# A change to a kernel

A Trainium2 kernel in raw Bass. Each change is traced through the code before it is run; then its result is given, and at the end why.

## The inputs

From the reference program:

~~~python
D_MODEL = 1024
BATCH = 1
SEQ = 256
DEPTH = 2
HEAD_DIM = 64
N_HEADS = D_MODEL // HEAD_DIM
D_FF = 4 * D_MODEL
DECAY_LORA = 64
AAA_LORA = 64
GATE_LORA = 160
N_SHIFT_MIX = 6
BLOCK_Q = 128
N_A_LAYERS = DEPTH // 2
N_B_LAYERS = DEPTH - N_A_LAYERS
NORM_EPS = 1e-6
GN_EPS = 64e-5
N_MIXERS = 2
NEG = -1e30
D_FF_2 = 4 * D_MODEL
RET_HEADS = 4
RET_DK = D_MODEL // RET_HEADS
RET_DV = 2 * RET_DK
RET_CHUNK = 128
RET_THETA = 10000.0
RET_IN = 2 * RET_HEADS * RET_DK + 2 * RET_HEADS * RET_DV
MOBA_HEADS = 8
MOBA_DH = D_MODEL // MOBA_HEADS
MOBA_BLOCK = 256
MOBA_TOPK = 3
MOBA_QCHUNK = 8
ROPE_THETA = 500000.0
ROPE_DIM = MOBA_DH // 4
MOBA_IN = 3 * MOBA_HEADS * MOBA_DH
_drawn_inputs = setup_inputs
def setup_inputs(seed=0):
    out = dict(first_inputs(seed))
    for name, value in second_inputs(seed + 1).items():
        if name != "x":
            out[name + "_2"] = value
    return out
def setup_inputs(seed=0):
    import zlib
    import numpy as np
    out = dict(_drawn_inputs(seed))
    spreads = {}
    factors = {'rwkv_w1': 8.0,
     'rwkv_w2': 8.0,
     'rwkv_a0': 2.977,
     'rwkv_a1': 3.052,
     'rwkv_a2': 3.171,
     'rwkv_k_k': 4.025,
     'rwkv_lnx_w': 2.787,
     'rwkv_lnx_b': 5.155,
     'kv_norm_g': 2.99,
     'k_norm_g': 5.84,
     'attn_norm_g': 5.918,
     'q_norm_g': 6.089,
     'ln_mlp_post_1_2': 2.787,
     'ln_mix_post_1_2': 2.904}
    for name, (base, spread) in spreads.items():
        noise = np.random.default_rng([zlib.crc32(name.encode()), seed]).standard_normal(out[name].shape)
        drawn = base * np.exp(spread * noise) if base else spread * noise
        out[name] = __import__('jax').numpy.asarray(drawn.astype(out[name].dtype))
    for name, factor in factors.items():
        out[name] = (out[name] * factor).astype(out[name].dtype)
    return out
~~~

## The kernel

This version passes the check below. Parts that the changes do not touch are left out, as marked.

~~~python
from contextlib import ExitStack
import numpy as np
import concourse.bass as bass
from concourse import mybir
F32 = mybir.dt.float32
F32R = mybir.dt.float32r
ACT = mybir.ActivationFunctionType
ALU = mybir.AluOpType
AXX = mybir.AxisListType.X
P = 128
D = 1024
T = 256
FF = 4096
MT = T // P
KT = D // P
RAW_RING, SPLIT_RING = 4, 2
UK, UN = 4, 512
NH = 16
HD = 64
LORA, GATE = 64, 160
RET_H, RET_DV = 4, 512
# ... lines 22 to 50 left out
U0, CHUNK0, READ_COUNT, UNITS = plan()
# ... lines 52 to 55 left out
TURNS = [("rwkv", "rwkv_norm_g", 8, True, 0), ("rwo", None, 8, False, 0), ("mlp0", "mlp_norm_g0", 8, True, 0),
# ... lines 57 to 61 left out
def turn_counts():
    turned, split, normed, b, s, n = [], [], [], 0, 0, 0
    for name, _, kt, norm, _ in TURNS:
# ... lines 65 to 67 left out
        b += kt // 2 if name != "attn" else 0
        s += kt // 2 if name != "rwkv" else 0
        n += 1 if norm else 0
    return turned, split, normed
# ... lines 72 to 78 stand in the diff
    f = np.float32
    i = np.arange(P)
# ... lines 81 to 98 stand in the diff
    h = np.arange(RET_H, dtype=f)
    lg = np.log(1.0 - 2.0 ** (-5.0 - h.astype(np.float64)))
    t = np.arange(T)
# ... lines 102 to 109 left out
    c["rope_cos"] = np.concatenate([np.cos(a2), np.cos(a2)], 0).astype(f)
    c["rope_sin"] = np.concatenate([-np.sin(a2), np.sin(a2)], 0).astype(f)
    perm = np.zeros((P, ROPE), f)
    j = np.arange(ROPE)
# ... lines 114 to 120 stand in the diff
            return ctx.enter_context(nc.sbuf_tensor(name, shape, dt))
        def sem(name):
            return ctx.enter_context(nc.semaphore(name))
        X = sb("X", [P, MT, D])
        raw = sb("raw", [P, RAW_RING, UK, UN])
# ... lines 126 to 130 left out
        keep = {n: sb(f"c_{n}", list(a[n].shape)) for n in CONST_KEEP if n != "causal"}
        ident = keep["ident"]
# ... lines 133 to 138 left out
        psum = [ctx.enter_context(nc.psum_tensor(f"bank{i}", [P, 512], F32)) for i in range(8)]
        def at(off, *dims):
            n = int(np.prod(dims))
            assert off + n <= NA, (off, dims)
            v = arena[:, off:off + n]
            names = "abcd"[:len(dims)]
            if len(dims) == 1:
                return v
            return v.rearrange(f"p ({' '.join(names)}) -> p {' '.join(names)}", **dict(zip(names, dims)))
        def gain(name, k):
            i = VECS.index(name)
            return vecs[:, i, k:k + 1]
# ... lines 151 to 160 left out
        state_scale = small[:, 64:72]
# ... lines 162 to 170 left out
        rT, kT, V, G = at(14592, KT, T), at(16640, KT, T), at(18688, MT, D), at(20736, MT, D)
        tw, ta, sga, sgb = at(22784, T), at(23040, T), at(23296, T), at(23552, T)
        k16 = kT.rearrange("p k (c t) -> p (k c) t", c=2)
        sT, aT, lwT = at(0, KT, T), at(2080, KT, T), at(4128, KT, T)
        LW = P + 1
        Lx = at(6176, KT * 2, LW)
        E1, E2 = at(8240, KT * 2, LW), at(0, KT * 2, LW)
        kkT, sqT, rn = at(10496, KT, T), at(12544, KT, T), at(22784, T)
# ... lines 179 to 190 stand in the diff
        LNROW = raw[:, 3].rearrange("p (i k) n -> p i (k n)", i=2)
        ones, mids = at(24064, P), small[:, 104:120].unsqueeze(2)
# ... lines 193 to 215 left out
        hi_done, lo_done, unit_used = sem("hi_done"), sem("lo_done"), sem("unit_used")
        acc_read = {"act": sem("acc_read_act"), "dve": sem("acc_read_dve")}
# ... lines 218 to 225 left out
        turned, turned_hi, turned_lo, hT_ready = sem("turned"), sem("turned_hi"), sem("turned_lo"), sem("hT_ready")
        residual, eps_ready = sem("residual"), sem("eps_ready")
        row_ready, half_done = sem("row_ready"), sem("half_done")
        pss_done, pms_done, psd_done, ptmp_done = (sem(n) for n in (
            "pss_done", "pms_done", "psd_done", "ptmp_done"))
        up_done, up_low, up_sum, square_done, h_hi, h_lo = (sem(n) for n in (
            "up_done", "up_low", "up_sum", "square_done", "h_hi", "h_lo"))
        dve_step, pool_step = sem("dve_step"), sem("pool_step")
        first_mixed, first_hi, first_lo, mixed, mix_hi, mix_lo, lora1, lora1_act, lora2, lora2_read = (sem(n) for n in (
            "first_mixed", "first_hi", "first_lo", "mixed", "mix_hi", "mix_lo", "lora1", "lora1_act", "lora2", "lora2_read"))
        lw_ready, centred, exps_ready, sq_ready, sums_ready, sums_ms, sums_sd, rn_ready, rn_spread, spread_read = (
            sem(n) for n in ("lw_ready", "centred", "exps_ready", "sq_ready", "sums_ready", "sums_ms", "sums_sd",
# ... lines 238 to 251 stand in the diff
            "f_prod", "f_z", "f_abs", "f_ln", "negc_ready", "zeroed", "bias_in"))
        logits, masked, maxed, expd, e_turned, pt_ready, av_prod, att_out = (sem(n) for n in (
            "logits", "masked", "maxed", "expd", "e_turned", "pt_ready", "av_prod", "att_out"))
        rope_swapped, rope_cos, roped = sem("rope_swapped"), sem("rope_cos"), sem("roped")
        rotated, scores, decayed, ret_prod, ret_ss, ret_ms, ret_sd, ret_out = (sem(n) for n in (
# ... lines 257 to 261 left out
        def _(sp):
# ... lines 263 to 300 left out
        def _(act):
# ... lines 302 to 307 left out
            def hi_upto(n):
                while done[0] < min(n, UNITS):
                    hi_unit(done[0])
                    done[0] += 1
# ... lines 312 to 334 left out
            def turn_hi(name, banks=None):
                i = TI[name]
                _, g, kt, _, half = TURNS[i]
                for b in banks or range(kt // 2):
# ... lines 339 to 341 left out
                    src = bank_kt(turn_bank(name, b))
# ... lines 343 to 364 left out
            def by_token(dst, func=ACT.Copy):
                return lambda n, j, b: act.activation(dst[:, j, n * UN:(n + 1) * UN], b[:, :], func,
                                                      scale=norm_rstd[:, j:j + 1])
# ... lines 368 to 491 left out
            act.activation(E1, Lx, ACT.Exp).then_inc(exps_ready, 1)
            act.activation(E2, Lx, ACT.Exp, scale=-1.0).then_inc(exps_ready, 1)
            act.activation(state_scale, state_scale, ACT.Exp).then_inc(scale_ready, 1)
            act.wait_ge(prepared, 1)
            head_squares(0, kkT)
            read_chunk("v", 1, by_token_plain(V))
            for b in range(4):
                act.wait_ge(lora2, 8 + b + 1)
                act.activation(G[:, b // 2, (b % 2) * UN:(b % 2 + 1) * UN], psum[4 + b][:, :], ACT.Copy)\
                    .then_inc(lora2_read, 1)
# ... lines 502 to 507 stand in the diff
                act.wait_ge(y_centred, r + 1)
# ... lines 509 to 542 stand in the diff
            hi_upto(U0["rwo"] + 4 + 1)
            turn_hi("mlp0", (0, 1))
            hi_upto(U0["rwo"] + 4 + 2)
            turn_hi("mlp0", (2, 3))
# ... lines 547 to 643 left out
        def _(dve):
            done = [0]
            steps = [0]
            def step(ins):
                steps[0] += 1
                ins.then_inc(dve_step, 1)
                dve.wait_ge(dve_step, steps[0])
# ... lines 651 to 782 left out
            def att_norm(a0, g, dh, O):
# ... lines 784 to 789 left out
                src = psum[6 + g % 2][:, :].rearrange("p (h m d) -> p m h d", h=per, m=MT)
# ... lines 791 to 888 left out
            dve.scalar_tensor_tensor(kT, sqT, 1.0, kT, ALU.add, ALU.mult).then_inc(prepared, 1)
            lo_upto(11)
            for b in range(4):
# ... lines 892 to 894 left out
                ins.then_inc(spread_read, 1)
            dve.wait_ge(spread_read, 4)
            lo_upto(12)
            dve.wait_ge(exps_ready, 2)
            kk16 = kkT.rearrange("p k (c t) -> p (k c) t", c=2)
            r16 = rT.rearrange("p k (c t) -> p (k c) t", c=2)
# ... lines 901 to 920 stand in the diff
                if part == 0:
                    dve.wait_ge(y_ready, 2 * r + 2)
                    step(dve.tensor_reduce(gn_mean, y, AXX, ALU.add))
                    step(dve.tensor_scalar(gn_mean, gn_mean, 1.0 / HD, None, ALU.mult))
                elif part == 1:
                    dve.tensor_tensor(y, y, gn_mean.unsqueeze(2).broadcast_to((P, 8, HD)), ALU.subtract)\
                        .then_inc(y_centred, 1)
                elif part == 2:
                    dve.wait_ge(y_squared, r + 1)
                    step(dve.tensor_reduce(gn_var, YQ.rearrange("p (h d) -> p h d", h=8), AXX, ALU.add))
                    dve.tensor_scalar(gn_var, gn_var, 1.0 / HD, GN_EPS, ALU.mult, ALU.add).then_inc(gn_ms, 1)
                elif part == 3:
                    dve.wait_ge(gn_sd, r + 1)
                    step(dve.reciprocal(gn_var, gn_var))
                    step(dve.tensor_tensor(y, y, gn_var.unsqueeze(2).broadcast_to((P, 8, HD)), ALU.mult))
                elif part == 4:
                    dve.wait_ge(gate_ready, r + 1)
                    step(dve.tensor_tensor(y2, y2, G[:, r // 2, (r % 2) * UN:(r % 2 + 1) * UN], ALU.mult))
# ... lines 939 to 997 stand in the diff
            for part in range(3, 6):
                group_norm(3, part)
            turn_lo("rwo", (2, 3))
# ... lines 1001 to 1059 left out
            for i, (name, dst) in enumerate((("rq", rQ), ("rk", rK))):
                for n in range(2):
# ... lines 1062 to 1065 left out
                    for j in range(2):
                        h, s = 2 * n + j, j
                        src = bank_kt((g % 2) * 2 + j)
# ... lines 1069 to 1160 left out
        def _(pool):
            pool.wait_ge(const_in, 16 * (len(CONST_KEEP) - 2))
            pool.wait_ge(lora2, 12)
            pool.dma_start(SPREAD.rearrange("p k f -> p (k f)"), a["head_spread"]).then_inc(spread_in, 16)
# ... lines 1165 to 1170 stand in the diff
                v3 = v.rearrange("p (h d) -> p h d", h=8)
                bs = bonus[:, c * NH + (r % 2) * 8:c * NH + (r % 2) * 8 + 8]
                pool.wait_ge(y_prod, 2 * r + 2)
                if c == 0:
                    pool.wait_ge(state_prod, 2 * r + 2)
                pool.tensor_tensor(v3, v3, bs.unsqueeze(2).broadcast_to((P, 8, HD)), ALU.mult).then_inc(pool_step, 1)
                pool.wait_ge(pool_step, n + 1)
                pool.tensor_tensor(v, v, LNROW[:, 1, cols], ALU.add).then_inc(pool_step, 1)
                pool.wait_ge(pool_step, n + 2)
# ... lines 1180 to 1192 stand in the diff
            pool.wait_ge(h_lo, 4 * MLP_STEPS)
            pool.dma_start(wf.rearrange("p k n -> p (k n)"), a["wf"]).then_inc(fox_in, 16)
            pool.dma_start(fbias[0:NH, :], a["f_bias"]).then_inc(fox_in, 16)
            pool.dma_start(fCAUSAL, a["causal"]).then_inc(fox_in, 16)
            pool.dma_start(SPREAD.rearrange("p k f -> p (k f)"), a["head_spread"]).then_inc(spread_in, 16)
            pool.memset(fKP, 0.0).then_inc(zeroed, 1)
            pool.wait_ge(spread_read, 12)
# ... lines 1200 to 1219 left out
        def _(pe):
# ... lines 1221 to 1261 left out
            def chunk(name, n, form, half=0, kts=KT, ready=None, mid=None, by_rows=False):
# ... lines 1263 to 1307 left out
            def mlp(i, after):
                b, name, t0 = U0[f"mlp{i}"], f"mlp{i}", 4 * MLP_STEPS * i
                def up(u, j, kg):
                    pe.wait_ge(lo_done, u + 1)
                    for f in range(UK):
                        t = 4 * j + f
                        bank = psum[up_bank(t)]
# ... lines 1315 to 1461 left out
            pe.wait_ge(const_in, 16 * (len(CONST_KEEP) - 2))
            head_sums(0, KKSQ)
# ... lines 1464 to 1509 stand in the diff
                            ins = pe.matmul(psum[7][:, 16 * cq + 2 * p:16 * cq + 2 * p + 2],
# ... lines 1511 to 1579 stand in the diff
            turn("rwo", Y, (0, 1))
# ... lines 1581 to 1590 left out
            chunk("fq", 0, "feature", 1, ready=lambda b: pe.wait_ge(turned_lo, SPLIT0[TI["fo"]]))
# ... lines 1592 to 1696 left out
def laid_out(i):
# ... lines 1698 to 1707 left out
    rows = {"lnx_w": f["rwkv_lnx_w"][0], "lnx_b": f["rwkv_lnx_b"][0]}
# ... lines 1709 to 1715 left out
    cols = np.arange(D).reshape(RET_H, P, 2).transpose(0, 2, 1).reshape(-1)
    ret, mo = f["w_in_0_2"], f["w_in_1_2"]
# ... lines 1718 to 1739 left out
~~~

## The check

Each version is built for the chip and then run in the instruction-level simulator with its race detector on. The run must end, and the outputs must be finite and agree with the reference within bounds. A version can fail by a data race, a semaphore race, a deadlock, NaN or inf, wrong values, a read of memory that it has not written, or a refusal by the build. The simulator fills memory that was never written with NaN and refuses most reads of bytes that still belong to an earlier tile.

## Change 1, to the kernel above

~~~diff
--- before.py
+++ after.py
@@ -72,7 +72,7 @@
 TURNED0, SPLIT0, NORM0 = turn_counts()
 RESIDUALS = {"rwkv": 0, "mlp0": 4, "kv": 8, "mlp1": 12, "ret": 16, "mlp2": 20, "moba": 24, "mlp3": 28}
 ROOTS = {"rwkv": 0, "kv": 1, "ret": 2, "moba": 3}
-FEEDS = ("mlp0", "kv", "attn", "mlp1", "ret", "mlp2", "moba", "mlp3")
+FEEDS = ("rwo", "mlp0", "kv", "attn", "mlp1", "ret", "mlp2", "moba", "mlp3")
 def turn_bank(name, b):
     return (6, 7, 4, 5)[b] if name in FEEDS else 4 + b % 4
 def constants():
@@ -81,18 +81,18 @@
     c = {"ident": np.eye(P, dtype=f)}
     strict = (i[:, None] < i[None, :]).astype(f)
     incl = (i[:, None] <= i[None, :]).astype(f)
-    c["pair_masks"] = np.concatenate([strict, incl, strict, incl], 1)
+    c["pair_masks"] = np.concatenate([strict, incl, incl], 1)
+    j = np.arange(HD)
     lm = []
-    for m in (1, 2, 4, 8, 16, 32, 64):
-        b = i // m
+    for m in (1, 2, 4, 8, 16, 32):
+        b = j // m
         lm.append(((b[:, None] % 2 == 1) & (b[None, :] == b[:, None] - 1)).astype(f))
-    c["first_mask"] = -lm[0].T
-    c["level_masks"] = np.concatenate(lm[1:], 1)
+    half = [strict[0:HD, 0:HD], -lm[0].T, -lm[0], np.eye(HD, dtype=f)] + lm[1:]
+    c["scan_masks"] = np.tile(np.concatenate(half, 1), (2, 1))
     c["head_window"] = np.zeros((P, 142), f)
     c["head_window"][i, 14 + i // HD] = 1.0
     c["head_spread"] = (i[:, None] == np.arange(D)[None, :] // HD).astype(f)
     c["head_blocks"] = (i[:, None] // HD == i[None, :] // HD).astype(f)
-    c["head_halves"] = np.stack([(i // HD == 0), (i // HD == 1)], 1).astype(f)
     c["ones_row"] = np.ones((1, KT * T), f)
     causal = np.where(i[:, None] >= i[None, :], 0.0, NEG).astype(f)
     c["causal"] = np.concatenate([causal, np.zeros((P, P), f), causal], 1)
@@ -114,7 +114,7 @@
     perm[(j + ROPE // 2) % ROPE, j] = 1.0
     c["rope_swap"] = perm
     return c
-CONST_KEEP = ["ident", "pair_masks", "first_mask", "level_masks", "head_window", "head_blocks", "head_halves", "causal"]
+CONST_KEEP = ["ident", "pair_masks", "scan_masks", "head_window", "head_blocks", "causal"]
 def build(nc, a, out):
     with ExitStack() as ctx:
         def sb(name, shape, dt=F32):
@@ -179,12 +179,14 @@
         AR = at(4128, KT * 2, 2, P)
         BE = aT
         Y = at(0, MT, D)
-        M = [at(8240 + 2048 * l, 4, 512) for l in range(2)]
-        TI_ = [at(12336 + 512 * l, 4, P) for l in range(2)]
-        TT_ = [at(13360 + 512 * l, 4, P) for l in range(2)]
-        PM = [at(14384 + 512 * l, 4, P) for l in range(2)]
+        MB, X2, TI_, TT_ = (at(10496 + 1024 * i, 2, KT, HD) for i in range(4))
+        PM = [at(1024, 2, KT, HD), at(8240, 2, KT, HD)]
+        M2 = [at(14592, 4, 3, P), raw[:, 2].rearrange("p k n -> p (k n)")[:, UN:4 * UN].rearrange(
+            "p (h b t) -> p h b t", h=4, b=3)]
+        KB = at(9264, 4, P)
         KKSQ = at(14592, KT, T)
         SA = [at(22784 + 256 * l, 256) for l in range(2)]
+        SR = [at(16128 + 256 * l, 256) for l in range(2)]
         S0 = at(23296, KT, P)
         BONUS = raw[:, 2].rearrange("p k (a t) -> p (k a) t", a=2)
         YQ = raw[:, 2, 0]
@@ -238,14 +240,17 @@
                              "rn_ready", "rn_spread", "spread_read"))
         bonus_prod, bonus_sum, bonus_read, prepared, rho_ready, scale_ready = (sem(n) for n in (
             "bonus_prod", "bonus_sum", "bonus_read", "prepared", "rho_ready", "scale_ready"))
-        pair_prod, pair_masked, first_ready, first_turned, inv_ready, half_prod, half_masked, step_prod, \
-            rhs_prod, rhs_ready, sa_prod, sa_ready, y_prod, y_ready, keys_turned, keys_ready, state_prod, \
+        pair_prod, pair_masked, half_prod, half_masked, inv_prod, inv_doubled, step_prod, doubled = (sem(n) for n in (
+            "pair_prod", "pair_masked", "half_prod", "half_masked", "inv_prod", "inv_doubled", "step_prod", "doubled"))
+        beta_prod, beta_ready, turn_prod, ti_ready, tt_half, tt_ready, corner_prod, corner_ready, p1_prod, p1_ready, \
+            t12_prod, t12_ready, t22_ready = (sem(n) for n in (
+                "beta_prod", "beta_ready", "turn_prod", "ti_ready", "tt_half", "tt_ready", "corner_prod",
+                "corner_ready", "p1_prod", "p1_ready", "t12_prod", "t12_ready", "t22_ready"))
+        rhs_prod, rhs_ready, sa_prod, sa_ready, y_prod, y_ready, keys_turned, keys_ready, state_prod, \
             state_ready = (sem(n) for n in (
-                "pair_prod", "pair_masked", "first_ready", "first_turned", "inv_ready", "half_prod",
-                "half_masked", "step_prod", "rhs_prod", "rhs_ready", "sa_prod", "sa_ready", "y_prod", "y_ready",
+                "rhs_prod", "rhs_ready", "sa_prod", "sa_ready", "y_prod", "y_ready",
                 "keys_turned", "keys_ready", "state_prod", "state_ready"))
         kappa_ready, cleared = sem("kappa_ready"), sem("cleared")
-        doubled, inv_prod, inv_doubled = sem("doubled"), sem("inv_prod"), sem("inv_doubled")
         y_centred, y_squared, gn_ms, gn_sd, y_done, gate_ready = (sem(n) for n in (
             "y_centred", "y_squared", "gn_ms", "gn_sd", "y_done", "gate_ready"))
         f_prod, f_z, f_abs, f_ln, negc_ready, zeroed, bias_in = (sem(n) for n in (
@@ -502,6 +507,13 @@
             hi_upto(U0["r"] + 2)
             head_roots(0)
             read_chunk("r", 0, by_feature(rT))
+            hi_upto(U0["r"] + 4)
+            def corner(c):
+                for f in range(2):
+                    act.wait_ge(corner_prod, 2 * c + f + 1)
+                    act.activation(X2[0:HD, f], psum[f][0:HD, :].rearrange("p (h s) -> p h s", h=KT), ACT.Copy)\
+                        .then_inc(corner_ready, 1)
+            corner(0)
             read_chunk("r", 1, by_feature(rT))
             hi_upto(U0["rwo"] + 2)
             def group_norm(r):
@@ -509,34 +521,37 @@
                 act.activation(YQ, Y[:, r // 2, (r % 2) * UN:(r % 2 + 1) * UN], ACT.Square).then_inc(y_squared, 1)
                 act.wait_ge(gn_ms, r + 1)
                 act.activation(gn_var, gn_var, ACT.Sqrt).then_inc(gn_sd, 1)
-            for r in range(4):
-                c = r // 2
-                for l in range(2):
-                    gi = 2 * r + l
-                    act.wait_ge(first_turned, gi + 1)
-                    act.activation(TI_[l], psum[2 + l][:, :].rearrange("p (h s) -> p h s", h=4), ACT.Copy)\
-                        .then_inc(inv_ready, 1)
-                if r >= 1:
-                    group_norm(r - 1)
-                if r == 0:
+            for c in range(2):
+                if c == 0:
                     act.wait_ge(bonus_sum, 1)
                     act.activation(bonus, psum[7][:, 0:32], ACT.Copy).then_inc(bonus_read, 1)
-                for l in range(2):
-                    act.wait_ge(rhs_prod, 2 * r + l + 1)
-                    act.activation(SA[l], psum[6 + l][:, 0:256], ACT.Copy, scale=-1.0).then_inc(rhs_ready, 1)
-                for l in range(2):
-                    act.wait_ge(sa_prod, 2 * r + l + 1)
-                    act.activation(SA[l], psum[6 + l][:, 0:256], ACT.Copy).then_inc(sa_ready, 1)
-                for l in range(2):
-                    q = (2 * r + l) % 4
-                    act.wait_ge(y_prod, 2 * r + l + 1)
-                    act.activation(Y[:, c, q * 256:(q + 1) * 256], psum[6 + l][:, 0:256], ACT.Copy)\
-                        .then_inc(y_ready, 1)
-                if c == 0:
-                    for l in range(2):
-                        act.wait_ge(keys_turned, 2 * r + l + 1)
-                        act.activation(PM[l], psum[l][:, :].rearrange("p (h s) -> p h s", h=4), ACT.Copy)\
+                else:
+                    corner(1)
+                    group_norm(0)
+                    group_norm(1)
+                for f in range(2):
+                    act.wait_ge(p1_prod, 2 * c + f + 1)
+                    act.activation(X2[HD:P, f], psum[f][HD:P, :].rearrange("p (h s) -> p h s", h=KT), ACT.Copy)\
+                        .then_inc(p1_ready, 1)
+                for f in range(2):
+                    act.wait_ge(t12_prod, 2 * c + f + 1)
+                    act.activation(PM[c][HD:P, f], TT_[HD:P, f], ACT.Copy).then_inc(t22_ready, 1)
+                    act.activation(PM[c][0:HD, f], psum[2 + f][0:HD, :].rearrange("p (h s) -> p h s", h=KT),
+                                   ACT.Copy, scale=-1.0).then_inc(t12_ready, 1)
+                for g in range(4):
+                    G_ = 4 * c + g
+                    act.wait_ge(rhs_prod, G_ + 1)
+                    act.activation(SR[g % 2], psum[4][:, 0:256], ACT.Copy, scale=-1.0).then_inc(rhs_ready, 1)
+                    if c == 0:
+                        act.wait_ge(keys_turned, g + 1)
+                        act.activation(KB, psum[6][:, :].rearrange("p (h s) -> p h s", h=4), ACT.Copy)\
                             .then_inc(keys_ready, 1)
+                    act.wait_ge(sa_prod, G_ + 1)
+                    act.activation(SA[g % 2], psum[4][:, 256:512], ACT.Copy).then_inc(sa_ready, 1)
+                    if c and g == 3:
+                        group_norm(2)
+                    act.wait_ge(y_prod, G_ + 1)
+                    act.activation(Y[:, c, g * 256:(g + 1) * 256], psum[5][:, 0:256], ACT.Copy).then_inc(y_ready, 1)
             turn_hi("rwo", (0, 1))
             group_norm(3)
             turn_hi("rwo", (2, 3))
@@ -901,20 +916,53 @@
             b16 = BE.rearrange("p k (c t) -> p (k c) t", c=2)
             step(dve.tensor_tensor(aT, kkT, aT, ALU.mult))
             dve.tensor_tensor(b16, b16, E2[:, :, 1:LW], ALU.mult).then_inc(prepared, 1)
-            dve.tensor_tensor(AR[:, :, 0], kk16, E1[:, :, 0:P], ALU.mult)
-            for n in range(2):
-                dve.wait_ge(acc_read["act"], READ_COUNT[CHUNK0["r"] + n][1])
-                q = slice(n * KT, (n + 1) * KT)
-                dve.tensor_tensor(AR[:, q, 1], r16[:, q], E1[:, q, 1:LW], ALU.mult).then_inc(rho_ready, 1)
-            dve.wait_ge(rho_ready, 2)
-            for blk in range(4):
-                ins = dve.memset(M[0][HD:P, :, blk * P:blk * P + HD], 0.0)
-            step(ins)
+            dve.tensor_tensor(AR[:, :, 0], kk16, E1[:, :, 0:P], ALU.mult).then_inc(prepared, 1)
             dve.wait_ge(scale_ready, 1)
             dve.wait_ge(const_in, 16 * (len(CONST_KEEP) - 2))
-            first4 = keep["first_mask"][:, :].unsqueeze(1).broadcast_to((P, 4, P))
-            ident4 = ident[:, :].unsqueeze(1).broadcast_to((P, 4, P))
-            pm = keep["pair_masks"]
+            masks = keep["scan_masks"][:, :].rearrange("p (i s) -> p i s", s=HD)
+            pm = keep["pair_masks"][:, :].rearrange("p (b t) -> p b t", b=3)
+            def eight(i):
+                return masks[:, i:i + 1].broadcast_to((P, KT, HD))
+            def bank8(b):
+                return psum[b][:, :].rearrange("p (h s) -> p h s", h=KT)
+            def prepare(c):
+                for f in range(2):
+                    dve.wait_ge(beta_prod, 2 * c + f + 1)
+                    dve.tensor_tensor(MB[:, f], bank8(4 + f), eight(0), ALU.mult).then_inc(beta_ready, 1)
+                for f in range(2):
+                    dve.wait_ge(turn_prod, 2 * c + f + 1)
+                    step(dve.tensor_tensor(TI_[:, f], bank8(6 + f), eight(2), ALU.mult))
+                    dve.tensor_tensor(TI_[:, f], TI_[:, f], eight(3), ALU.add).then_inc(ti_ready, 1)
+            def level(c, i, work):
+                for f in range(2):
+                    n = 10 * c + 2 * i + f
+                    dve.wait_ge(half_prod, n + 1)
+                    dve.tensor_tensor(PM[c][:, f], bank8(f), eight(4 + i), ALU.mult).then_inc(half_masked, 1)
+                work(i)
+                for f in range(2):
+                    n = 10 * c + 2 * i + f
+                    dve.wait_ge(inv_prod, n + 1)
+                    dve.tensor_tensor(TI_[:, f], TI_[:, f], bank8(2 + f), ALU.subtract).then_inc(inv_doubled, 1)
+                    dve.wait_ge(step_prod, n + 1)
+                    dve.tensor_tensor(TT_[:, f], TT_[:, f], bank8(4 + f), ALU.subtract).then_inc(doubled, 1)
+            def pair_mask(c, g):
+                G_ = 4 * c + g
+                if G_ >= 2:
+                    dve.wait_ge(y_prod, G_ - 1)
+                if c == 0 and g < 2:
+                    dve.wait_ge(cleared, g + 1)
+                for h in range(4):
+                    dve.wait_ge(pair_prod, 4 * G_ + h + 1)
+                    b = psum[h][:, 0:3 * P].rearrange("p (b t) -> p b t", b=3)
+                    for rows, ts in ((slice(0, HD), slice(0, HD)), (slice(0, P), slice(HD, P))):
+                        ins = dve.tensor_tensor(M2[g % 2][rows, h, :, ts], b[rows, :, ts], pm[rows, :, ts], ALU.mult)
+                    ins.then_inc(pair_masked, 1)
+            def state(g):
+                dve.wait_ge(state_prod, g + 1)
+                for pp in range(2):
+                    p = 2 * g + pp
+                    dve.scalar_tensor_tensor(S0[:, p], psum[7][:, pp * P:(pp + 1) * P], state_scale[:, p:p + 1],
+                                             keep["head_blocks"][:, :], ALU.mult, ALU.mult).then_inc(state_ready, 1)
             def group_norm(r, part):
                 y2 = Y[:, r // 2, (r % 2) * UN:(r % 2 + 1) * UN]
                 y = y2.rearrange("p (h d) -> p h d", h=8)
@@ -939,59 +987,41 @@
                 else:
                     dve.tensor_tensor(y2, y2, V[:, r // 2, (r % 2) * UN:(r % 2 + 1) * UN], ALU.add)\
                         .then_inc(y_done, 1)
-            for r in range(4):
-                c = r // 2
-                for l in range(2):
-                    gi = 2 * r + l
-                    if gi == 1:
-                        dve.wait_ge(cleared, 4)
-                    for h in range(4):
-                        b = psum[4 * l + h]
-                        dve.wait_ge(pair_prod, 4 * gi + h + 1)
-                        for rows, ts in ((slice(0, HD), slice(0, HD)), (slice(0, P), slice(HD, P))):
-                            m4, b4, k4 = (x[rows].rearrange("p (b t) -> p b t", b=4)[:, :, ts]
-                                          for x in (M[l][:, h], b[:, :], pm[:, :]))
-                            ins = dve.tensor_tensor(m4, b4, k4, ALU.mult)
-                        ins.then_inc(pair_masked, 1)
-                    dve.wait_ge(pair_masked, 4 * gi + 4)
-                    step(dve.tensor_tensor(TT_[l], M[l][:, :, 0:P], first4, ALU.mult))
-                    dve.tensor_tensor(TT_[l], TT_[l], ident4, ALU.add).then_inc(first_ready, 1)
-                if r == 0:
+            def first_work(i):
+                if i < 2:
+                    dve.wait_ge(acc_read["act"], READ_COUNT[CHUNK0["r"] + i][1])
+                    q = slice(i * KT, (i + 1) * KT)
+                    dve.tensor_tensor(AR[:, q, 1], r16[:, q], E1[:, q, 1:LW], ALU.mult).then_inc(rho_ready, 1)
+                elif i == 2:
+                    dve.wait_ge(rho_ready, 2)
+                    dve.wait_ge(kappa_ready, 1)
+                    dve.wait_ge(lo_done, U0["rwo"])
+                    for p in range(KT):
+                        ins = dve.scalar_tensor_tensor(BONUS[:, p].rearrange("p (c t) -> p c t", c=2),
+                                                       AR[:, 2 * p:2 * p + 2, 1], gain("r_k", p),
+                                                       k16[:, 2 * p:2 * p + 2], ALU.mult, ALU.mult)
+                    ins.then_inc(bonus_prod, 1)
+                elif i == 3:
                     lo_upto(U0["rwo"] + 2)
-                for i in range(6):
-                    lm = keep["level_masks"][:, i * P:(i + 1) * P].unsqueeze(1).broadcast_to((P, 4, P))
-                    for l in range(2):
-                        n = 12 * r + 2 * i + l
-                        dve.wait_ge(half_prod, n + 1)
-                        dve.tensor_tensor(PM[l], psum[l][:, :].rearrange("p (h s) -> p h s", h=4), lm, ALU.mult)\
-                            .then_inc(half_masked, 1)
-                    if r >= 1:
-                        group_norm(r - 1, i)
-                    elif i == 0:
-                        dve.wait_ge(kappa_ready, 1)
-                        dve.wait_ge(lo_done, U0["rwo"])
-                        for p in range(KT):
-                            ins = dve.scalar_tensor_tensor(BONUS[:, p].rearrange("p (c t) -> p c t", c=2),
-                                                           AR[:, 2 * p:2 * p + 2, 1], gain("r_k", p),
-                                                           k16[:, 2 * p:2 * p + 2], ALU.mult, ALU.mult)
-                        ins.then_inc(bonus_prod, 1)
-                    for l in range(2):
-                        n = 12 * r + 2 * i + l
-                        if i < 5:
-                            dve.wait_ge(inv_prod, 10 * r + 2 * i + l + 1)
-                            dve.tensor_tensor(TI_[l], TI_[l], psum[2 + l][:, :].rearrange("p (h s) -> p h s", h=4),
-                                              ALU.subtract).then_inc(inv_doubled, 1)
-                        dve.wait_ge(step_prod, n + 1)
-                        dve.tensor_tensor(TT_[l], TT_[l], psum[4 + l][:, :].rearrange("p (h s) -> p h s", h=4),
-                                          ALU.subtract).then_inc(doubled, 1)
+            def norm_work(i):
+                for r, part in ([(0, 0), (0, 1)], [(0, 2), (0, 3), (0, 4)], [(0, 5), (1, 0), (1, 1)],
+                                [(1, 2), (1, 3)], [(1, 4), (1, 5)])[i]:
+                    group_norm(r, part)
+            prepare(0)
+            dve.wait_ge(kappa_ready, 1)
+            for c in range(2):
+                if c:
+                    prepare(1)
+                for i in range(5):
+                    level(c, i, norm_work if c else first_work)
+                for g in range(4):
+                    pair_mask(c, g)
+                    if c == 0 and g:
+                        state(g - 1)
                 if c == 0:
-                    for l in range(2):
-                        p0 = 2 * (2 * r + l)
-                        dve.wait_ge(state_prod, 2 * r + l + 1)
-                        for pp in range(2):
-                            dve.scalar_tensor_tensor(S0[:, p0 + pp], psum[2 + l][:, pp * P:(pp + 1) * P],
-                                                     state_scale[:, p0 + pp:p0 + pp + 1], keep["head_blocks"][:, :],
-                                                     ALU.mult, ALU.mult).then_inc(state_ready, 1)
+                    state(3)
+            for part in range(6):
+                group_norm(2, part)
             for part in range(3):
                 group_norm(3, part)
             turn_lo("rwo", (0, 1))
@@ -1165,6 +1195,15 @@
             pool.wait_ge(prepared, 2)
             pool.wait_ge(exps_ready, 2)
             pool.tensor_tensor(k16, k16, E2[:, :, 1:LW], ALU.mult).then_inc(kappa_ready, 1)
+            def first_turn(c):
+                masks = keep["scan_masks"][:, :].rearrange("p (i s) -> p i s", s=HD)
+                for f in range(2):
+                    pool.wait_ge(beta_ready, 2 * c + f + 1)
+                    pool.tensor_tensor(TT_[:, f], MB[:, f], masks[:, 1:2].broadcast_to((P, KT, HD)), ALU.mult)\
+                        .then_inc(tt_half, 1)
+                    pool.wait_ge(tt_half, 2 * c + f + 1)
+                    pool.tensor_tensor(TT_[:, f], TT_[:, f], masks[:, 3:4].broadcast_to((P, KT, HD)), ALU.add)\
+                        .then_inc(tt_ready, 1)
             def gate(r):
                 c, cols, n = r // 2, slice((r % 2) * UN, (r % 2 + 1) * UN), 3 * r
                 v, gt = V[:, c, cols], G[:, c, cols]
@@ -1180,13 +1219,15 @@
                 pool.tensor_tensor(v, v, gt, ALU.mult).then_inc(pool_step, 1)
                 pool.wait_ge(pool_step, n + 3)
                 pool.tensor_tensor(gt, gt, LNROW[:, 0, cols], ALU.mult).then_inc(gate_ready, 1)
+            first_turn(0)
             pool.wait_ge(rho_ready, 2)
-            for blk in range(4):
-                pool.memset(M[1][:, :, blk * P:blk * P + HD], 0.0).then_inc(cleared, 1)
+            pool.memset(M2[0][HD:P, :, :, 0:HD].rearrange("p h b t -> p (h b) t"), 0.0).then_inc(cleared, 1)
             pool.wait_ge(lo_done, U0["rwo"])
             for i in range(2):
                 pool.dma_start(LNROW[:, i], a[ROWS[i]].partition_broadcast(P)).then_inc(lnrow_in, 16)
             pool.wait_ge(bonus_read, 1)
+            pool.memset(M2[1][HD:P, :, :, 0:HD].rearrange("p h b t -> p (h b) t"), 0.0).then_inc(cleared, 1)
+            first_turn(1)
             pool.wait_ge(lnrow_in, 32)
             for r in range(4):
                 gate(r)
@@ -1464,46 +1505,82 @@
             chunk("r", 0, "feature", 0, ready=lambda b: pe.wait_ge(mix_lo, 2))
             pe.wait_ge(lora2_read, 12)
             head_spread(0, rn)
-            chunk("r", 1, "feature", 0)
-            pe.wait_ge(spread_read, 4)
-            pe.wait_ge(prepared, 3)
-            pe.wait_ge(kappa_ready, 1)
-            pe.wait_ge(rho_ready, 1)
-            for r in range(4):
-                c = r // 2
-                if r:
-                    pe.wait_ge(rho_ready, 2)
-                    pe.wait_ge(y_ready, 2 * r)
-                    pe.wait_ge(state_ready, 4 * min(r, 2))
-                for l in range(2):
-                    gi = 2 * r + l
-                    p0 = 2 * (gi % 4)
-                    for pp in range(2):
-                        if gi == 0 and pp == 1:
-                            pe.wait_ge(acc_read["act"], READ_COUNT[CHUNK0["r"] + 1][1])
-                        for s, src in enumerate((BE, kT)):
-                            for f in range(2):
-                                half = slice(f * HD, (f + 1) * HD)
-                                ins = pe.matmul(psum[4 * l + 2 * pp + f][:, s * T:(s + 1) * T],
-                                                src[half, p0 + pp, c * P:(c + 1) * P], AR[half, (p0 + pp) * 2 + c],
-                                                start=(s == 0), stop=(s == 1))
-                                if s:
-                                    ins.then_inc(pair_prod, 1)
-                for i in range(6):
-                    for l in range(2):
+            def half_tiles(c, f, blk):
+                rows, ts = slice(f * HD, (f + 1) * HD), slice(c * P + blk * HD, c * P + (blk + 1) * HD)
+                return rows, ts, slice(blk * HD, (blk + 1) * HD)
+            def prepare(c):
+                if c == 0:
+                    pe.wait_ge(spread_read, 4)
+                    pe.wait_ge(prepared, 4)
+                    pe.wait_ge(acc_read["act"], READ_COUNT[CHUNK0["r"]][1])
+                else:
+                    pe.wait_ge(sa_ready, 4)
+                    pe.wait_ge(y_ready, 4)
+                    pe.wait_ge(keys_ready, 4)
+                    pe.wait_ge(state_ready, 8)
+                    pe.wait_ge(pair_masked, 16)
+                for turned_ in range(2):
+                    for p in range(KT):
+                        for f, blk in ((0, 0), (1, 1), (0, 1), (1, 0)):
+                            rows, ts, cols = half_tiles(c, f, blk)
+                            o = psum[4 + 2 * turned_ + f][cols, p * HD:(p + 1) * HD]
+                            be, kap = BE[rows, p, ts], AR[rows, 2 * p + c, 0, cols]
+                            ins = pe.matmul(o, kap if turned_ else be, be if turned_ else kap, start=(p == 0),
+                                            stop=(p == KT - 1))
+                            if p == KT - 1 and (f, blk) in ((0, 1), (1, 0)):
+                                ins.then_inc(turn_prod if turned_ else beta_prod, 1)
+                for p in range(KT):
+                    for f in range(2):
+                        rows, ts, _ = half_tiles(c, f, 0)
+                        ins = pe.matmul(psum[f][0:HD, p * HD:(p + 1) * HD], BE[rows, p, ts], AR[rows, 2 * p + c, 0, HD:P],
+                                        start=(p == 0), stop=(p == KT - 1))
+                        if p == KT - 1:
+                            ins.then_inc(corner_prod, 1)
+            chunk("r", 1, "feature", 0, mid=(4, lambda: prepare(0)))
+            def both(bank, w, x, f):
+                for p in range(KT):
+                    for blk in range(2):
+                        rows = slice(blk * HD, (blk + 1) * HD)
+                        ins = pe.matmul(psum[bank][rows, p * HD:(p + 1) * HD], w[rows, f, p], x[rows, f, p],
+                                        start=(p == 0), stop=(p == KT - 1))
+                return ins
+            def pair_products(c, g):
+                G_ = 4 * c + g
+                if g:
+                    pe.wait_ge(pair_masked, 4 * G_)
+                for pp in range(2):
+                    p = 2 * g + pp
+                    for s, src in enumerate((kT, BE)):
+                        for f in range(2):
+                            rows = slice(f * HD, (f + 1) * HD)
+                            b = psum[2 * pp + f]
+                            w = src[rows, p, c * P:(c + 1) * P]
+                            if s == 0:
+                                pe.matmul(b[:, 0:2 * P], w, AR[rows, 2 * p + c], start=True, stop=False)
+                            else:
+                                pe.matmul(b[:, 2 * P:3 * P], w, AR[rows, 2 * p + c, 1], start=False, stop=True)\
+                                    .then_inc(pair_prod, 1)
+            def carried(c, g, bank, which):
+                for pp in range(2):
+                    p = 2 * g + pp
+                    pe.matmul(psum[bank][:, pp * P:(pp + 1) * P], AR[:, 2 * p + c, which], S0[:, p],
+                              start=(pp == 0), stop=False)
+            for c in range(2):
+                if c:
+                    prepare(1)
+                for i in range(5):
+                    for f in range(2):
+                        n = 10 * c + 2 * i + f
                         if i == 0:
-                            pe.wait_ge(first_ready, 2 * r + l + 1)
-                            for h in range(4):
-                                ins = pe.transpose(psum[2 + l][:, h * P:(h + 1) * P], TT_[l][:, h], ident[:, :])
-                            ins.then_inc(first_turned, 1)
-                            pe.wait_ge(inv_ready, 2 * r + l + 1)
+                            pe.wait_ge(ti_ready, 2 * c + f + 1)
+                            pe.wait_ge(tt_ready, 2 * c + f + 1)
+                            pe.wait_ge(corner_ready, 2 * c + f + 1)
+                            if c == 0 and f == 0:
+                                pe.wait_ge(acc_read["act"], READ_COUNT[CHUNK0["r"] + 1][1])
                         else:
-                            pe.wait_ge(inv_doubled, 10 * r + 2 * (i - 1) + l + 1)
-                        for h in range(4):
-                            ins = pe.matmul(psum[l][:, h * P:(h + 1) * P], M[l][:, h, 0:P], TI_[l][:, h],
-                                            start=(h == 0), stop=(h == 3))
-                        ins.then_inc(half_prod, 1)
-                    if r == 0 and i == 2:
+                            pe.wait_ge(inv_doubled, n - 1)
+                        both(f, MB, TI_, f).then_inc(half_prod, 1)
+                    if c == 0 and i == 4:
                         pe.wait_ge(bonus_prod, 1)
                         for q in range(2 * KT):
                             cq, p = q // KT, q % KT
@@ -1511,69 +1588,87 @@
                                             BONUS[:, p, cq * P:(cq + 1) * P], keep["head_window"][:, 14:16],
                                             start=(q == 0), stop=(q == 2 * KT - 1))
                         ins.then_inc(bonus_sum, 1)
-                    for l in range(2):
-                        pe.wait_ge(half_masked, 12 * r + 2 * i + l + 1)
+                    for f in range(2):
+                        n = 10 * c + 2 * i + f
+                        pe.wait_ge(half_masked, n + 1)
                         if i:
-                            pe.wait_ge(doubled, 12 * r + 2 * (i - 1) + l + 1)
-                        if i < 5:
-                            for h in range(4):
-                                ins = pe.matmul(psum[2 + l][:, h * P:(h + 1) * P], TT_[l][:, h], PM[l][:, h],
-                                                start=(h == 0), stop=(h == 3))
-                            ins.then_inc(inv_prod, 1)
-                        for h in range(4):
-                            ins = pe.matmul(psum[4 + l][:, h * P:(h + 1) * P], PM[l][:, h], TT_[l][:, h],
-                                            start=(h == 0), stop=(h == 3))
-                        ins.then_inc(step_prod, 1)
-                def carried(l, p0, which):
-                    for pp in range(2):
-                        pe.matmul(psum[6 + l][:, pp * P:(pp + 1) * P], AR[:, (p0 + pp) * 2 + c, which],
-                                  S0[:, p0 + pp], start=(pp == 0), stop=False)
-                if r == 0:
+                            pe.wait_ge(doubled, n - 1)
+                        both(2 + f, TT_, PM[c], f).then_inc(inv_prod, 1)
+                        both(4 + f, PM[c], TT_, f).then_inc(step_prod, 1)
+                for f in range(2):
+                    pe.wait_ge(inv_doubled, 10 * c + 8 + f + 1)
+                    for p in range(KT):
+                        ins = pe.matmul(psum[f][HD:P, p * HD:(p + 1) * HD], X2[0:HD, f, p], TI_[0:HD, f, p],
+                                        start=(p == 0), stop=(p == KT - 1))
+                    ins.then_inc(p1_prod, 1)
+                for f in range(2):
+                    pe.wait_ge(doubled, 10 * c + 8 + f + 1)
+                    pe.wait_ge(p1_ready, 2 * c + f + 1)
+                    for p in range(KT):
+                        ins = pe.matmul(psum[2 + f][0:HD, p * HD:(p + 1) * HD], X2[HD:P, f, p], TT_[HD:P, f, p],
+                                        start=(p == 0), stop=(p == KT - 1))
+                    ins.then_inc(t12_prod, 1)
+                pe.wait_ge(t12_ready, 2 * c + 2)
+                pe.wait_ge(t22_ready, 2 * c + 2)
+                if c == 0:
+                    pe.wait_ge(kappa_ready, 1)
+                    pe.wait_ge(rho_ready, 2)
                     pe.wait_ge(bonus_read, 1)
-                for l in range(2):
-                    p0 = 2 * ((2 * r + l) % 4)
+                pair_products(c, 0)
+                for g in range(4):
+                    G_ = 4 * c + g
+                    pe.wait_ge(pair_masked, 4 * G_ + 4)
+                    if G_:
+                        pe.wait_ge(sa_ready, G_)
                     if c:
-                        carried(l, p0, 0)
+                        pe.wait_ge(state_ready, 2 * g + 2)
+                        carried(c, g, 4, 0)
                     for h in range(4):
-                        hd = (2 * p0 + h) * HD
-                        ins = pe.matmul(psum[6 + l][:, h * HD:(h + 1) * HD], M[l][:, h, 2 * P:3 * P],
-                                        V[:, c, hd:hd + HD], start=(c == 0 and h == 0), stop=(h == 3))
+                        hd = (4 * g + h) * HD
+                        ins = pe.matmul(psum[4][:, h * HD:(h + 1) * HD], M2[g % 2][:, h, 0], V[:, c, hd:hd + HD],
+                                        start=(c == 0 and h == 0), stop=(h == 3))
                     ins.then_inc(rhs_prod, 1)
-                for l in range(2):
-                    pe.wait_ge(rhs_ready, 2 * r + l + 1)
-                    pe.wait_ge(doubled, 12 * r + 10 + l + 1)
-                    for h in range(4):
-                        ins = pe.matmul(psum[6 + l][:, h * HD:(h + 1) * HD], TT_[l][:, h],
-                                        SA[l][:, h * HD:(h + 1) * HD], start=(h == 0), stop=(h == 3))
-                    ins.then_inc(sa_prod, 1)
-                for l in range(2):
-                    p0 = 2 * ((2 * r + l) % 4)
-                    pe.wait_ge(sa_ready, 2 * r + l + 1)
-                    if c:
-                        carried(l, p0, 1)
-                    for h in range(4):
-                        hd = (2 * p0 + h) * HD
-                        o = psum[6 + l][:, h * HD:(h + 1) * HD]
-                        pe.matmul(o, M[l][:, h, P:2 * P], SA[l][:, h * HD:(h + 1) * HD], start=(c == 0 and h == 0),
-                                  stop=False)
-                        ins = pe.matmul(o, M[l][:, h, 3 * P:4 * P], V[:, c, hd:hd + HD], start=False,
-                                        stop=(h == 3))
-                    ins.then_inc(y_prod, 1)
-                if c == 0:
-                    for l in range(2):
-                        p0 = 2 * (2 * r + l)
+                    if g < 3:
+                        pair_products(c, g + 1)
+                    if c == 0:
+                        if g:
+                            pe.wait_ge(keys_ready, g)
                         for s, src in enumerate((BE, kT)):
                             for pp in range(2):
                                 k = (2 * s + pp) * P
-                                ins = pe.transpose(psum[l][:, k:k + P], src[:, p0 + pp, 0:P], ident[:, :])
+                                ins = pe.transpose(psum[6][:, k:k + P], src[:, 2 * g + pp, 0:P], ident[:, :])
                         ins.then_inc(keys_turned, 1)
-                    for l in range(2):
-                        p0 = 2 * (2 * r + l)
-                        pe.wait_ge(keys_ready, 2 * r + l + 1)
+                    pe.wait_ge(rhs_ready, G_ + 1)
+                    for h in range(4):
+                        p, f = 2 * g + h // 2, h % 2
+                        pe.matmul(psum[4][0:HD, 256 + h * HD:256 + (h + 1) * HD], TT_[0:HD, f, p],
+                                  SR[g % 2][0:HD, h * HD:(h + 1) * HD], start=(h == 0), stop=(h == 3))
+                    for h in range(4):
+                        p, f = 2 * g + h // 2, h % 2
+                        ins = pe.matmul(psum[4][HD:P, 256 + h * HD:256 + (h + 1) * HD], PM[c][:, f, p],
+                                        SR[g % 2][:, h * HD:(h + 1) * HD], start=(h == 0), stop=(h == 3))
+                    ins.then_inc(sa_prod, 1)
+                    if G_:
+                        pe.wait_ge(y_ready, G_)
+                    if c:
+                        carried(c, g, 5, 1)
+                    for h in range(4):
+                        hd = (4 * g + h) * HD
+                        pe.matmul(psum[5][:, h * HD:(h + 1) * HD], M2[g % 2][:, h, 1], V[:, c, hd:hd + HD],
+                                  start=(c == 0 and h == 0), stop=False)
+                    pe.wait_ge(sa_ready, G_ + 1)
+                    for h in range(4):
+                        ins = pe.matmul(psum[5][:, h * HD:(h + 1) * HD], M2[g % 2][:, h, 2],
+                                        SA[g % 2][:, h * HD:(h + 1) * HD], start=False, stop=(h == 3))
+                    ins.then_inc(y_prod, 1)
+                    if c == 0:
+                        pe.wait_ge(keys_ready, g + 1)
+                        if g:
+                            pe.wait_ge(state_ready, 2 * g)
                         for pp in range(2):
-                            o = psum[2 + l][:, pp * P:(pp + 1) * P]
-                            pe.matmul(o, PM[l][:, pp], SA[l][:, pp * P:(pp + 1) * P], start=(pp == 0), stop=False)
-                            ins = pe.matmul(o, PM[l][:, 2 + pp], V[:, 0, (p0 + pp) * P:(p0 + pp + 1) * P],
+                            o = psum[7][:, pp * P:(pp + 1) * P]
+                            pe.matmul(o, KB[:, pp], SA[g % 2][:, pp * P:(pp + 1) * P], start=(pp == 0), stop=False)
+                            ins = pe.matmul(o, KB[:, 2 + pp], V[:, 0, (2 * g + pp) * P:(2 * g + pp + 1) * P],
                                             start=False, stop=(pp == 1))
                         ins.then_inc(state_prod, 1)
             pe.wait_ge(y_done, 3)
~~~

### Trace

1. Hunks in order.
- `FEEDS` gains "rwo": its turns move from banks 4..7 to 6,7,4,5.
- Constants: `pair_masks` has three blocks, `scan_masks` nine of 64 columns; `CONST_KEEP` shrinks from 8 names to 6.
- Views: `MB`, `X2`, `TI_`, `TT_`, `PM`, `M2`, `KB`, `SR`.
- Semaphores: beta, turn, corner, p1, t12, t22, tt and others added; first_* and inv_ready removed.
- ACT: `corner`, p1/t12 reads, one loop per group g.
- DVE: `prepare`, `level`, `pair_mask`, `state`, new places for `group_norm`.
- Pool: `first_turn`, two memsets.
- PE: `prepare` in the middle of chunk r 1, half-size levels, merged corner, per-group products on banks 4 to 7.

2. Arena map in floats. `MB` 10496..11520, `X2` ..12544, `TI_` ..13568, `TT_` ..14592. `PM[0]` 1024..2048, `PM[1]` 8240..9264, `KB` 9264..9776, `M2[0]` 14592..16128, `SR` 16128..16640. `kT` starts at 16640 and `AR` ends at 8224, so neither is touched. `M2[1]` is floats 512..2048 of raw slot 2; `YQ` keeps 0..512.

3. Does `MB` or `X2` overwrite a live `kkT` (10496..12544)? The last printed reader is `AR[:, :, 0] = kk16 * E1`, now the fourth `prepared`. PE waits `prepared, 4` before beta and corner, and the writers wait `beta_prod` and `corner_prod`. `sqT` is under `TI_`/`TT_`; its printed reader is the earlier `kT` update. The count fits: pool waits 2 for `kT`, the old PE waited 3 including `b16`, and `AR` makes 4.

4. Does `PM[0]` overwrite `E2` (0..2064)? Pool still reads `E2` for `k16`. DVE has `dve.wait_ge(kappa_ready, 1)` between `prepare(0)` and level 0. `Y[:, 1]` also covers `PM[0]`, but is first written at G_=4, after the c=0 products; that order passes through `sa_ready, 4`.

5. `M2[0]` and `SR` are on `rT`; `KB` is on `E1`. Their last reads are the two rho multiplies. The pool memset waits `rho_ready, 2`, and PE waits it before pair products, rhs and keys. `M2[1]` is on `BONUS`: its memset waits `bonus_read, 1`, and DVE waits `cleared, g + 1`. The memset covers rows 64.. and t 0..63; the two DVE pieces cover exactly the rest. No unwritten corner reaches a matmul.

6. Mid-chunk cycle? DVE reaches the fourth `prepared` after `lo_upto(12)`, so hi unit 11 is needed. ACT does `hi_upto(U0["r"] + 4)` before `corner(0)`, so it does not block on PE's mid call first. PE's wait for read r 0 is met earlier on ACT. Read r 1 follows `corner(0)`, and PE waits it only at level 0, after the chunk. The body of `chunk` and its use of `mid` are left out.

7. Banks in `prepare(0)`: beta 4,5, turned 6,7, corner 0,1. The old code used banks 0,1 after `rho_ready, 1` and guarded 2,3 by read r 1, so chunk r 1 is on 2,3. `spread_read` and `lora2_read` are waited. Bank depends on f, the operand row half, so two row tiles never share a bank here. At p=7 the order is (0,0),(1,1),(0,1),(1,0): `beta_prod` 1 means both halves of bank 4, 2 means both of bank 5. The Trainium skill says matmuls start and complete in program order.

8. `both` places row tile 0 in partitions 0..63 and row tile 64 in 64..127 of one bank. Could that collide? The skill's PSUM page quotes a vendor warning against different row tiles sharing a bank, but measures the error for one bank and quadrant, and says each bank in each partition is a separate RAM. The quadrants here are disjoint. The p==0 start of each half clears only its own quadrants. This remains a small risk, without a failing overlap.

9. Level algebra: `MB` masked by strict is L transposed. `MB.T @ TI_`, masked, is L21·T1; `TT_.T @ PM` gives T·PM, and `PM.T @ TT_` its transpose. Mask indices 4..8 are m=2..32. Counts: c=0, i=1, f=0 gives n=2, with `inv_doubled, 1` and `doubled, 1`; c=1, i=4, f=1 gives n=19, with 18. Each equals the preceding update of that f; at i=0, `ti_ready` and `tt_ready` replace them.

10. Corner: `X2[0:64]` holds L21 transposed; p1 writes L21·T11 to 64..127; t12 gives (T22 L21 T11) transposed; ACT negates it into `PM[c][0:HD]` and copies T22's transpose below. Then `PM.T @ SR` is the second half of sa. Last-level updates are waited through `10 * c + 8 + f + 1`. ACT's write to `PM` follows `t12_prod`, after PE's level reads.

11. Pair blocks: kT against both AR rows gives blocks 0 and 1; BE against AR row 1 gives block 2, matching strict, incl, incl. start=True clears the bank, and block 2 with start=False overwrites clear bits. Rhs uses 0, y uses 1 with V and 2 with SA.

12. Group loop. G_=0: four masks, rhs bank 4, next pairs, keys bank 6, then `rhs_ready, 1` before sa in the other half of bank 4. y is in bank 5, state in bank 7. G_=3 waits `sa_ready, 3`, `y_ready, 3`, `state_ready, 6`. G_=7 waits 32 masks and `state_ready, 8`. DVE refills `M2` at G_=2 after `y_prod, 1`. `KB` is rewritten only after the next `keys_turned`, queued after the previous state product; bank 6 waits `keys_ready, g`. Bonus bank 7 follows `ti_ready`, and state follows `bonus_read`.

13. Turn to c=1: PE waits sa 4, y 4, keys 4, state 8, masks 16. DVE finishes `state(3)` before `prepare(1)`. Pool's `first_turn(1)` waits beta 3 and 4, produced after `sa_ready, 4`, so `TT_` has no remaining c=0 reader. Gate(0) comes later, but DVE first needs it at level i=1, while pool needs only beta. No cycle closes.

14. Norms: ACT's gn 0 and 1 precede p1, while DVE supplies them during levels 0..4, which need no later ACT work. Gn 2 needs y 6; ACT reaches it after y 7, and DVE after its pair masks. `YQ` and `gn_var` reuse is ordered by `y_centred`, `gn_ms`, `gn_sd` and `step`. Gate(2) waits `y_prod, 6`, covering heads 0..7 of c=1.

15. Pool reads only SBUF in `first_turn`, with `tt_half` between dependent instructions. Each DVE instruction has at most one PSUM input. `const_in` becomes 64, matching two names fewer in an unchanged rule. Constants shrink.

16. "rwo" on 6,7: both are idle after c=1's `ti_ready`; 4,5 follow for the second pair, after the last group norm. ACT's turn reads use `turn_bank`; the other turn bodies are left out, as are the refill wait of raw slot 2 and any other user of `head_halves`. Nothing printed contradicts them.

17. No fault follows from printed lines. The riskiest new access is `M2[1]` over `BONUS`, closed by `pool.wait_ge(bonus_read, 1)` before the memset and DVE's `cleared` wait. The residual risks are the omitted helpers and the shared-bank row tiles. The forecast is a pass.

Verdict before the run: it passes the check (chance of passing: 82 in 100).

### Result

The version passed the check. It also gave the right result on a Trainium2 chip.

## Why change 1 passed

A near version failed with a data race:

~~~text
PsumBankConflict: PSUM bank conflict (core 0): PE WRITE(bank5) and the earlier Activation READ(bank5) both use PSUM bank 5, partitions 0-31, and nothing orders them: the earlier instruction is Activation instruction #128 and engine PE is only synchronized with Activation instructions through #127.
Prior Instruction I-740 : ACT Activation wait:S[y_prod]>=8 out=[dt.float32@arena_set+1792:[[24320, 128], [1, 256]]] in=[dt.float32@bank5_set:[[512, 128], [1, 256]], 0, 1, 0] func=ActivationFunctionType.Copy  update:S[y_ready]++1
[cut]
~~~

From that version to this one:

~~~diff
--- before.py
+++ after.py
@@ -73,5 +73,5 @@
 RESIDUALS = {"rwkv": 0, "mlp0": 4, "kv": 8, "mlp1": 12, "ret": 16, "mlp2": 20, "moba": 24, "mlp3": 28}
 ROOTS = {"rwkv": 0, "kv": 1, "ret": 2, "moba": 3}
-FEEDS = ("mlp0", "kv", "attn", "mlp1", "ret", "mlp2", "moba", "mlp3")
+FEEDS = ("rwo", "mlp0", "kv", "attn", "mlp1", "ret", "mlp2", "moba", "mlp3")
 def turn_bank(name, b):
     return (6, 7, 4, 5)[b] if name in FEEDS else 4 + b % 4
~~~

The weak place is the handover from the scan to the "rwo" turn. Change 1 puts every y product in `psum[5]`. ACT reads the last one in `act.activation(Y[:, c, g * 256:(g + 1) * 256], psum[5][:, 0:256], ACT.Copy)`, after `y_prod` reaches 8. PE waits only for `y_ready, G_`, at most 7, inside the loop, and then `pe.wait_ge(y_done, 3)`. The third `y_done` comes from `group_norm(2)`, whose DVE part waits `y_ready` 6. So nothing printed makes PE wait for the eighth read before `turn("rwo", Y, (0, 1))`.

The line that keeps this right is "rwo" in `FEEDS`: `turn_bank` then gives banks 6 and 7 to turns 0 and 1. In c=1 these banks are used only by `prepare(1)`, and `ti_ready` closes their readers.

Without it the near version gets `4 + b % 4`, banks 4 and 5. Its message names the ACT read with `wait:S[y_prod]>=8` and a PE write to bank 5; that write is likely the transpose of turn 1. Bank 4 was safe, because PE waits `sa_ready` 8. In the kernel before the change, y was on banks 6 and 7, so turns on 4 and 5 did not meet it. The rule is the message's; the Trainium skill's PSUM page also forbids two engines on one bank and quadrant at once.

The trace in hindsight. The forecast was right. Step 16 decided it: it put turns 0 and 1 on banks 6 and 7, idle after c=1's `ti_ready`. It did not show why banks 4 and 5 would fail, that the eighth `y_ready` is unwaited at `pe.wait_ge(y_done, 3)`; step 17 ranked `M2[1]` over `BONUS` as riskiest instead. The recounted values hold, among them `const_in` 64, 32 masks and `state_ready` 8.

Steps 6, 7 and 16 leaned on the left-out bodies of `chunk` and the turns; the order before turns 2 and 3 on banks 4 and 5 is also unprinted. The simulator run settles these for the checker. The chip run, reported separately, gave the right result with the row tiles of step 8 sharing a bank.

To carry over. When a change moves a loop's last product to another PSUM bank, check the first PE write to that bank after the loop, and count whether its waits cover the final read and not just the one before it.
